# A change to a kernel

A Trainium2 kernel in raw Bass. Each change is traced through the code before it is run; then its result is given, and at the end why.

## The inputs

From the reference program:

~~~python
D_MODEL = 1024
BATCH = 1
SEQ = 2048
DEPTH = 1
DEC_BATCH = 8
DEC_SEQ = 8
PAST_LEN = 4096
PAGE_SIZE = 128
SSM_WIDTH = D_MODEL // 2
SSM_GROUP = 16
N_SSM_GROUPS = SSM_WIDTH // SSM_GROUP
SSM_STATE = 64
ATTN_WIDTH = D_MODEL - SSM_WIDTH
HEAD_DIM = 64
N_HEADS = ATTN_WIDTH // HEAD_DIM
N_KV_HEADS = 2
GQA = N_HEADS // N_KV_HEADS
KV_WIDTH = N_KV_HEADS * HEAD_DIM
IN_WIDTH = SSM_WIDTH + ATTN_WIDTH + 2 * KV_WIDTH
WINDOW = 128
BLOCK = 128
NUM_BUCKETS = 32
MAX_DISTANCE = 128
N_EXPERT_GROUPS = 4
EXPERTS_PER_GROUP = 4
N_EXPERTS = N_EXPERT_GROUPS * EXPERTS_PER_GROUP
TOP_K = 2
D_EXPERT = 256
N_MOD = 6
EPS = 1e-6
NEG_INF = -1e30
kernel_name = "hymba_s5_swa_sink_hmoe_decode_step"
~~~

The reference program's inputs, by name, type and shape:

~~~text
x_prompt: float32 [1, 2048, 1024]
x_sample: float32 [8, 8, 1024]
cache_k: float32 [1, 8, 128, 2, 64]
cache_v: float32 [1, 8, 128, 2, 64]
state_ssm_re: float32 [1, 8, 32, 64]
state_ssm_im: float32 [1, 8, 32, 64]
c_prompt: float32 [1, 1024]
c_sample: float32 [8, 1024]
rel_bias_table: float32 [32, 8]
w_ada: float32 [1, 1024, 6144]
b_ada: float32 [1, 6144]
g_pre_mix: float32 [1, 1024]
g_post_mix: float32 [1, 1024]
g_pre_ffn: float32 [1, 1024]
g_post_ffn: float32 [1, 1024]
w_in: float32 [1, 1024, 1280]
ssm_lam_re: float32 [1, 32, 64]
ssm_lam_im: float32 [1, 32, 64]
ssm_log_dt: float32 [1, 32]
ssm_b_re: float32 [1, 32, 64, 16]
ssm_b_im: float32 [1, 32, 64, 16]
ssm_c_re: float32 [1, 32, 16, 64]
ssm_c_im: float32 [1, 32, 16, 64]
ssm_d: float32 [1, 512]
w_glu: float32 [1, 512, 512]
b_glu: float32 [1, 512]
attn_sinks: float32 [1, 8]
g_ssm_out: float32 [1, 512]
g_attn_out: float32 [1, 512]
w_out: float32 [1, 1024, 1024]
w_group_router: float32 [1, 1024, 4]
b_group_router: float32 [1, 4]
w_expert_router: float32 [1, 1024, 4, 4]
b_expert_router: float32 [1, 4, 4]
w_exp_gate: float32 [1, 16, 1024, 256]
w_exp_up: float32 [1, 16, 1024, 256]
w_exp_down: float32 [1, 16, 256, 1024]
~~~

## The kernel

This version passes the check below. Parts that the changes do not touch are left out, as marked.

~~~python
import math
from contextlib import ExitStack
import numpy as np
import concourse.bass as bass
from concourse import mybir
F32 = mybir.dt.float32
F32R = mybir.dt.float32r
BF16 = mybir.dt.bfloat16
I32 = mybir.dt.int32
U32 = mybir.dt.uint32
ALU = mybir.AluOpType
ACT = mybir.ActivationFunctionType
AX = mybir.AxisListType
P = 128
D = 1024
KD = D // P
# ... lines 17 to 30 left out
WIN = 128
NBUCKET = 32
NH, NKV, GQ = 8, 2, 4
NE, EPG, NEG_ = 16, 4, 4
# ... lines 35 to 37 left out
class Semaphores:
# ... lines 39 to 42 left out
    def get(self, name):
        self.held.append(self.nc.alloc_semaphore(name=name))
# ... lines 45 to 58 left out
    def sb(self, name, shape, dt=F32):
        return self.stack.enter_context(self.nc.sbuf_tensor(f"{self.tag}_{name}", shape, dt))
# ... lines 61 to 66 left out
class Routing:
    def place(self, nc, area, at):
        self.area, self.at = area, at
# ... lines 70 to 75 left out
    def constants(self, s):
        self.first_gu = [s.sem(f"first_gu{e}") for e in range(NSL)]
        self.x2_stored, self.hn_stored = s.sem("x2_stored"), s.sem("hn_stored")
        self.rc, self.before = (s.stack.enter_context(s.nc.sbuf_tensor(f"route_{n}", [P, w], F32, side="right")) for n, w in (("rc", RCW), ("before", P)))
# ... lines 80 to 85 left out
class Steps:
    def __init__(self, eng, sem):
        self.eng, self.sem, self.base, self.n = eng, sem, 0, 0
    def then(self, ins):
        ins.then_inc(self.sem, 1)
        self.n += 1
        self.eng.wait_ge(self.sem, self.base + self.n)
    def mark(self, ins):
        ins.then_inc(self.sem, 1)
        self.n += 1
# ... lines 96 to 124 left out
def front(nc, T, top, cT):
    with Stage(nc, top, "fr") as s:
# ... lines 127 to 149 left out
        ident, junk = s.sb("ident", [P, P]), s.sb("junk", [P, D], BF16)
# ... lines 151 to 164 left out
        ps_t, ps_m, ps_x = s.ps("ps_t", [P, 2, 512]), s.ps("ps_m", [P, 3, 512]), s.ps("ps_x", [P, 3, 512])
# ... lines 166 to 176 left out
        squared, meaned, rooted, rstd_ready = (s.sem(n) for n in ("squared", "meaned", "rooted", "rstd"))
        hn_ready, t_done, moved_a, moved_v = s.sem("hn_ready"), s.sem("t_done"), s.sem("moved_a"), s.sem("moved_v")
        mm_done, out_a, out_v = s.sem("mm_done"), s.sem("out_a"), s.sem("out_v")
        reduced, sins, step, pstep, e_ready, singles = (s.sem(n) for n in ("reduced", "sins", "step", "pstep", "e_ready", "singles"))
# ... lines 181 to 276 left out
        def _(pool):
# ... lines 278 to 284 left out
            for h in range(2):
                at = 64 + 32 * h
# ... lines 287 to 536 left out
        def _(dve):
# ... lines 538 to 540 left out
            def ts(out, a, s1, s2, o1, o2):
                then(vec.tensor_scalar(out, a, s1, s2, o1, o2))
            def tt(out, a, b, op):
                then(vec.tensor_tensor(out, a, b, op))
# ... lines 545 to 568 left out
            def move(t):
                for h in range(2):
                    part = slice(4 * h, 4 * h + 4)
# ... lines 572 to 823 left out
        self.tab, self.neg, self.hot = s.sb("tab", [NBUCKET + 1, NH]), s.sb("neg", [NBUCKET + 1, COPIES, NH]), s.sb("hot", [NBUCKET + 1, BW])
# ... lines 825 to 849 left out
        sb = held.sb
        self.ident, self.sink, self.bias = sb("ident", [P, P]), sb("sink", [P, NH]), sb("bias", [P, NH, 2 * WIN])
# ... lines 852 to 872 left out
        sb = s.sb
# ... lines 874 to 892 left out
        for r, part in enumerate(("re", "im")):
# ... lines 894 to 901 left out
def s5(nc, T, top, cT, first, proj_stored):
    with Stage(nc, top, "s5") as s:
        ident, swap = first.ident, s.sb("swap", [P, P])
# ... lines 905 to 921 left out
        states, y_done, yT_ready, y_flipped, y_out = (s.sem(n) for n in ("states", "y_done", "yT_ready", "y_flipped", "y_out"))
        turned, added, g_ready, a_ready, b_ready, h_ready = (s.sem(n) for n in ("turned", "added", "g_ready", "a_ready", "b_ready", "h_ready"))
# ... lines 924 to 996 left out
        def _(act):
            C = nc.scalar.activation
# ... lines 999 to 1191 left out
RG = 32
PIECES = 4
class MixingWeights:
    def __init__(self, held, plan):
        sb = held.sb
# ... lines 1197 to 1199 left out
        at = -(-held.nc.sbuf_base // 32) * 32
# ... lines 1201 to 1209 left out
        sb = held.sb
        self.y, self.at, self.z2 = sb("y", [P, 2, SW]), sb("at", [P, 2, AW]), sb("z2", [P, 2, SW])
# ... lines 1212 to 1258 left out
        sb = s.sb
# ... lines 1260 to 1263 left out
def attention(nc, T, top, mw, first, early, staging):
# ... lines 1265 to 1267 left out
    with Stage(nc, top, "at") as s:
        ident, bias, sink, qk = first.ident, first.bias, first.sink, first.qk
# ... lines 1270 to 1283 left out
        ps_s, ps_q, ps_t, ps_o = s.ps("ps_s", [P, 4, 512]), s.ps("ps_q", [P, 512]), s.ps("ps_t", [P, 2, 512]), s.ps("ps_o", [P, 512])
# ... lines 1285 to 1422 left out
        def _(dve):
# ... lines 1424 to 1431 left out
            def minima(p, half):
# ... lines 1433 to 1443 left out
                else:
                    k0 = WIN * blocks_of(ORDER[p])[0]
                    dve.wait_ge(sunk, 1)
                    for h in HEADS[half]:
                        at = h % 2 * 2 * WIN
# ... lines 1449 to 1518 left out
        def _(pe):
# ... lines 1520 to 1550 left out
            def scores(p, half):
# ... lines 1552 to 1562 left out
                else:
                    t = ORDER[p]
                    k0 = WIN * blocks_of(t)[0]
                    for g in range(2):
                        for kv in range(NKV):
                            rows, h = slice(kv * HD, (kv + 1) * HD), kv * GQ + 2 * half + g
                            at = g * 2 * WIN
# ... lines 1570 to 1572 left out
            def turn(p, half):
# ... lines 1574 to 1583 left out
                else:
                    for n, h in enumerate(HEADS[half]):
                        for k in blocks_of(ORDER[p]):
                            at = (n % 2 * 2 + k) * P
# ... lines 1588 to 1645 left out
def mixing(nc, T, top, m, lg, plan, ident):
    with Stage(nc, top, "mx") as s:
        w_rt, b_glu, g_s, g_a, mod = m.w_rt, m.b_glu, m.g_s, m.g_a, m.mod
        y, at, x = m.y, m.at, s.sb("x", [P, 2, D])
# ... lines 1650 to 1659 left out
        ps_t, ps_g, ps_m, ps_z = s.ps("ps_t", [P, 2, 512]), s.ps("ps_g", [P, 512]), s.ps("ps_m", [P, 2, D]), s.ps("ps_z", [P, 512])
# ... lines 1661 to 1663 left out
        S = {n: s.sem(n) for n in names}
        blk = s.block()
        HALF = NPT // 2
        LAST = NT - 1
# ... lines 1668 to 1673 left out
        def run(eng, step, pairs=HALF - 1):
# ... lines 1675 to 1749 left out
        def _(pool):
            nc.gpsimd.memset(half[:, :], -0.5).then_inc(S["halved"], 1)
            pool.wait_ge(S["halved"], 1)
            def power(u, src, col, n, scales, part, ready):
                pool.wait_ge(S[src], u.t + 1)
                pool.sem_inc(S["passed"], 1)
                a = st[:, u.par, :]
                for m, c in enumerate(scales):
                    last = nc.gpsimd.tensor_scalar(a[:, col + m:col + m + 1], a[:, col + m:col + m + 1], c, EPS, ALU.mult, ALU.add)
                    last.then_inc(S[part], 1)
                pool.wait_ge(S[part], u.t * len(scales) + len(scales))
# ... lines 1761 to 1775 left out
        def _(act):
# ... lines 1777 to 1783 left out
            def square_attn(u):
                A(j4[:, :], at[:, u.par, :], ACT.Square, accum_out=st[:, u.par, 5:6]).then_inc(S["ss5"], 1)
# ... lines 1786 to 1832 left out
            for n in ("sq_ready", "th1_ready"):
                act.sem_inc(S[n], 2)
# ... lines 1835 to 1842 left out
            end = Tile(0, LAST)
            act.dma_start(x2v[:, LAST:LAST + 1, :], x[:, end.par, :].unsqueeze(1)).then_inc(plan.x2_stored, 16)
            act.wait_ge(S["hn_ready"], NT)
            act.dma_start(hnv[:, LAST:LAST + 1, :], hn[:, end.par, :].unsqueeze(1)).then_inc(plan.hn_stored, 16)
# ... lines 1847 to 1850 left out
        def _(dve):
# ... lines 1852 to 1860 left out
            def move_z(u, hi=zT[:, :, :], lo=z_lo[:, :, :]):
                dve.wait_ge(S["z_hi"], u.t + 1)
                vec.tensor_tensor(lo, ps_z[:, :].rearrange("p (k n) -> p k n", k=4), hi.bitcast(F32), ALU.subtract).then_inc(S["z_moved"], 1)
            def move_h(u):
                for h in range(2):
                    part = slice(4 * h, 4 * h + 4)
                    dve.wait_ge(S["h_moved_a"], u.t * 2 + h + 1)
                    vec.tensor_tensor(h_lo[:, part, :], ps_t[:, h, :].rearrange("p (k n) -> p k n", k=4), hT[:, part, :].bitcast(F32),
                                      ALU.subtract).then_inc(S["h_moved_v"], 1)
# ... lines 1870 to 1876 left out
            def norms(u):
                dve.wait_ge(S["r34"], u.t + 1)
                vec.scalar_tensor_tensor(hc[:, u.par, 0:SW], o4[:, :], st[:, u.par, 6:7], g_s[:, :], ALU.mult, ALU.mult)
                vec.scalar_tensor_tensor(hc[:, u.par, SW:], at[:, u.par, :], st[:, u.par, 7:8], g_a[:, :], ALU.mult, ALU.mult).then_inc(S["hc_ready"], 1)
# ... lines 1881 to 1928 left out
            for n, k in (("z_ready", 1), ("glu_used", 1), ("mix_used", 2), ("lg_used", 1), ("g_step", 2), ("w_ready", 2)):
                dve.sem_inc(S[n], k)
# ... lines 1931 to 1952 left out
        def _(pe):
# ... lines 1954 to 1992 left out
            def route(u):
# ... lines 1994 to 1996 left out
                for k in range(KD):
                    at = k % 4 * RG
# ... lines 1999 to 2026 left out
            end = Tile(0, LAST)
# ... lines 2028 to 2037 left out
NWHOLE, NPAIR = 38, 5
# ... lines 2039 to 2041 left out
NSL = 3
# ... lines 2043 to 2054 left out
MAGIC_R = 12582912.0
RC = {}
# ... lines 2057 to 2072 left out
def moe(nc, T, top, lg, plan_in):
    E16 = [P, NT, NE]
    with Stage(nc, top, "ex") as s:
        rc, before = plan_in.rc, plan_in.before
# ... lines 2077 to 2079 left out
        wd_hi, ident = s.sb("wd_hi", [P, 2, D], F32R), s.sb("ident", [P, P])
        own = lambda name, at, shape, dt=F32: nc.alloc_sbuf_tensor_at(f"ex_{name}", shape, dt, offset=at)
        at = -(-nc.sbuf_base // 32) * 32
        x_lo_odd = s.sb("x_lo_odd", [P, KD, P], F32R)
        before_h, ones_h, A = own("before_h", at, [P, P], BF16), own("ones_h", at + 256, [P, P], BF16), own("A", at + 512, E16, BF16)
        f17 = {n: own(n, at + 1088 + k * 96, [P, NT]) for k, n in enumerate(("mg", "gp", "m1", "m2", "e2", "den", "top1"))}
        f68 = {n: own(n, at + 1760 + k * 288, [P, NT, 4]) for k, n in enumerate(("ohg", "eq", "ex", "sel", "tmp", "oh1", "oh2"))}
        plan_in.fence(s)
        s.sb("gap", [P, 16])
        nt, end, begin = s.sb("nt", [P, NE]), s.sb("end", [P, NE]), s.sb("begin", [P, NE])
        sd, st_, sp_ = (s.sb(n, [P, 2 * NT]) for n in ("sd", "stau", "srow"))
        tail = s.sb("tail", [P, NT, 4])
# ... lines 2092 to 2098 stand in the diff
        wgu, wd = plan_in.wgu, plan_in.wd
        x, at_xT = s.sb("x", [P, U, D + 4]), -(-nc.sbuf_base // 32) * 32
        xT = [s.sb(f"xT{n}", [P, KD, P], F32R) for n in range(2)]
        xT_whole = [own(f"xT_whole{n}", at_xT + n * KD * P * 4, [P, KD, P]) for n in range(2)]
        at_x_lo = -(-nc.sbuf_base // 32) * 32
# ... lines 2104 to 2108 left out
        wd_lo, a_hi, a_lo = (s.sb(n, [P, 2, k], F32R) for n, k in (("wd_lo", D), ("a_hi", P), ("a_lo", P)))
        wd_spare = [own("wd_spare0", at_wd_hi, [P, 2, D]), own("wd_spare1", at_row5, [P, 2, D])]
        aT = own("aT", at_row5 + 2 * D * 4, [P, 2, P])
        at_lo = -(-nc.sbuf_base // 32) * 32
        w_lo = s.sb("w_lo", [P, 2, KD * 2 * DE], F32R)
# ... lines 2114 to 2120 stand in the diff
        cmp_h = o_all[0:1, 0:2 * NHALF * NE].rearrange("p (a h e) -> p a h e", a=2, e=NE)
        hits = [o_all[:, a:a + (NT * NTILE + 1) // 2].bitcast(BF16)[:, 0:NT * NTILE].rearrange("p (t n) -> p t n", n=NTILE) for a in (6 * TE, 2 * TE)]
        sumt, slot = o_all[:, 4 * TE:5 * TE].rearrange("p (e t) -> p e t", t=NT), o_all[:, 5 * TE:6 * TE].rearrange("p (t e) -> p t e", e=NE)
        ps_t, ps_h, ps_a, ps_o = s.ps("ps_t", [P, 2, 512]), s.ps("ps_h", [P, 2, 512]), s.ps("ps_a", [P, 512]), s.ps("ps_o", [P, D])
        G2 = wd[:, 4 * D:6 * D].rearrange("p (n d) -> p n d", d=D)
        spare_hi, spare_lo = (nc.alloc_sbuf_tensor_at(f"ex_spare{n}", [P, 8, D], F32, offset=at) for n, at in enumerate((at_hi, at_lo)))
        x2_first, row5 = own("x2_first", at_x_lo, [P, D]), own("row5", at_row5, [P, 768])
        x2_of = lambda t: x2_first[:, :] if t < 1 else spare_hi[:, t - 1, :] if t < 5 else spare_lo[:, t - 5, :] if t < 9 else wgu[:, (t - 9) * D:(t - 8) * D]
        w5 = lambda k: wd[:, k * D:(k + 1) * D] if k < 6 else w5_rest[:, k - 6, :]
        bias5, gain5, c5 = row5[:, 0:256], row5[:, 256:512], row5[:, 512:768].rearrange("p (k n) -> p k n", k=KD)
        norm, eps = s.sb("norm", [P, NT, 3]), s.sb("eps", [P, 1])
# ... lines 2132 to 2138 stand in the diff
        C = {n: rc[:, a:a + w] for n, (a, w) in RC.items()}
        half = lambda n: slice(0, NT) if n == 0 else slice(NT, 2 * NT)
        blk = s.block()
        for n in range(U):
# ... lines 2143 to 2149 left out
        for e in range(NSL):
# ... lines 2151 to 2156 left out
        LAST = NT - 1
# ... lines 2158 to 2172 left out
        def _(sp):
            w_row5 = T["w_ada"][0, :, 5 * D:6 * D].rearrange("(k p) n -> p k n", p=P)
            sp.sem_inc(S["gu", 0], 32)
            sp.sem_inc(S["d", 0], 16)
            sp.dma_start(ident[:, :], T["ident"]).then_inc(S["ident_in"], 16)
            sp.dma_start(wd[:, :].rearrange("p (k n) -> p k n", n=D), w_row5[:, 0:6, :]).then_inc(S["w5_in"], 16)
            sp.dma_start(c5, T["cT"].rearrange("p (k n) -> p k n", k=KD)).then_inc(S["w5_in"], 16)
            plan_in.load_first(sp, T, range(NSL - 1, NSL))
            sp.wait_ge(plan_in.hn_stored, 16)
            sp.dma_start(w5_rest[:, :, :], w_row5[:, 6:8, :]).then_inc(S["w5_in"], 16)
            sp.wait_ge(S["mm5"], 1)
            for e in range(NSL):
                sp.dma_start(d_slots[:, e, :, :], dv[:, e, :, :]).then_inc(S["first_d", e], 16)
            def store_row5():
                sp.wait_ge(S["row5"], 1)
                for a in range(4):
                    sp.dma_start(T["mods"][:, 5, a * 256:(a + 1) * 256], bias5[32 * a:32 * a + NRW, :]).then_inc(S["out5"], 16)
            sp.wait_ge(S["planned"], 1)
            def expert(t):
                e = sp.value_load(plan[0:1, 0, bass.ds(t, 1)], min_val=0, max_val=NE - 1)
                fresh = sp.value_load(plan[0:1, 1, bass.ds(t, 1)], min_val=0, max_val=1)
                return e, fresh, sp.value_load(plan[0:1, 2, bass.ds(t, 1)], min_val=0, max_val=NSL - 1)
            def gate_up_weights(t, n):
                e, fresh, slot = expert(t)
                sp.wait_ge(S["w_split"], t * PARTS + PARTS)
                for half, view in enumerate((gv, uv)):
                    sp.dma_start(gu_slots[:, bass.ds(slot, 1), half, :], view[:, bass.ds(e, 1), :], cond=fresh).then_inc(S["gu", n], 16)
            def down_weights(t, n):
                e, fresh, slot = expert(t)
                sp.wait_ge(S["d_done"], t + 1)
                sp.dma_start(d_slots[:, bass.ds(slot, 1), :, :], dv[:, bass.ds(e, 1), :, :], cond=fresh).then_inc(S["d", n], 16)
# ... lines 2204 to 2224 left out
            def half_gate_up(step, side):
                ring = GU_RING[side]
                e, there = half_expert(step, side, side == 0 and 1 <= step < ring)
                if step >= ring:
                    sp.wait_ge(S["gu_done"], NWHOLE + step - ring + 1)
                elif side or step == 0:
                    sp.wait_ge(S["w_split"], (NWHOLE + NSL) * PARTS)
                else:
                    sp.wait_ge(S["gu_done"], NWHOLE - 1 if step < 3 else NWHOLE)
                for half, view in enumerate((gv, uv)):
                    sp.dma_start(gu_of(step, side)[:, half, :].unsqueeze(1), view[:, bass.ds(e, 1), :], **there).then_inc(S["half_gu", side, step % ring], 16)
            def half_down(step, side):
                ring = D_RING[side]
                e, there = half_expert(step, side, side == 0 and 1 <= step < ring)
                if step >= ring:
                    sp.wait_ge(S["d_done"], NSL + NWHOLE + step - ring + 1)
                elif side or step == 0:
                    sp.wait_ge(S["d_split"], 2 * NWHOLE)
                else:
                    sp.wait_ge(S["d_done"], NSL + NWHOLE)
                sp.dma_start(d_of(step, side).unsqueeze(1), dv[:, bass.ds(e, 1), :, :], **there).then_inc(S["half_d", side, step % ring], 16)
            def load_x2_past(step, tiles):
                sp.wait_ge(S["gu_done"], NWHOLE + step + 1)
# ... lines 2248 to 2253 left out
            sp.wait_ge(S["halved"], 1)
# ... lines 2255 to 2285 left out
            sp.wait_ge(S["d_done"], NSL + NTILE)
            sp.wait_ge(S["out5"], 4 * 16)
            sp.dma_start(G2[:, 0, :], mod_row(T, 5)).then_inc(S["G2_in"], 16)
            sp.wait_ge(S["st_even"], (EVEN + 1) * 16)
            sp.wait_ge(S["st_odd"], (ODD + 1) * 16)
            for t in range(NT):
                load_f(t)
                if t == 8:
                    for b in range(DB):
                        sp.dma_start(G2[b * DT:(b + 1) * DT, 1, :], mod_row(T, 5, 1 + b, DT)).then_inc(S["G2_samples"], 16)
            sp.wait_ge(S["y_out"], NT * 16)
        @blk.gpsimd
        def _(pool):
            pool.dma_start(free[0:16, 0:2], T["rconst"][0:16, 0:2]).then_inc(S["st_even"], 16)
            pool.dma_start(free[0:16, 2:4], T["rconst"][0:16, 2:4]).then_inc(S["st_odd"], 16)
            nc.gpsimd.memset(row5[:, 0:512], 0.0).then_inc(S["cleared5"], 1)
            pool.wait_ge(S["cleared5"], 1)
            for a in range(4):
# ... lines 2304 to 2309 stand in the diff
            chain = Steps(pool, S["weighed"])
            def weigh(t):
                n = t % U
                pool.wait_ge(S["x", n], (t // U + 1) * 16)
                chain.then(nc.gpsimd.tensor_scalar(eq2[:, :], x[:, n, D + 2:], C["place"][:, t:t + 1], None, ALU.is_equal))
                chain.then(nc.gpsimd.tensor_tensor(wt2[:, :], eq2[:, :], x[:, n, D:D + 2], ALU.mult))
                nc.gpsimd.tensor_tensor(wt[:, n:n + 1], wt2[:, 0:1], wt2[:, 1:2], ALU.add).then_inc(S["wt_ready"], 1)
            def gather(t):
                pool.indirect_dma_start(x[:, t % U, :], None, T["hn2"], bass.IndirectOffsetOnAxis(rows[:, t:t + 1], 0)).then_inc(S["x", t % U], 16)
            def store(t):
# ... lines 2320 to 2322 left out
                pool.indirect_dma_start(T["acc"], bass.IndirectOffsetOnAxis(to[:, t:t + 1], 0), o[:, t % 2, :], None, compute_op=ALU.add).then_inc(sem("st", t % 2), 16)
            def refill(t):
                pool.wait_ge(S["x_flipped"], t + 1)
# ... lines 2326 to 2331 left out
            pool.wait_ge(S["to_ready"], 1)
# ... lines 2333 to 2340 left out
            for n, t in enumerate(BY_POOL):
                pool.wait_ge(S["x2", t], 16)
                pool.wait_ge(S["gained"], n + 1)
                nc.gpsimd.tensor_tensor(f_of(t), f_of(t), x2_of(t), ALU.add).then_inc(S["y_pool"], 1)
        @blk.scalar
        def _(act):
            act.sem_inc(S["o_out_a"], 2)
            A = nc.scalar.activation
            act.wait_ge(S["de"], 1)
            A(f68["ex"][:, :, :], f68["ex"][:, :, :], ACT.Exp).then_inc(S["exped"], 1)
            act.wait_ge(S["de"], 2)
            A(f17["e2"][:, :], f17["e2"][:, :], ACT.Exp).then_inc(S["exped"], 1)
            def move_x(t, par):
                act.wait_ge(S["x_flipped"], t + 1)
                for h in range(2):
                    A(xT[par][:, 4 * h:4 * h + 4, :], ps_t[:, h, :].rearrange("p (k n) -> p k n", k=4), ACT.Copy).then_inc(S["x_moved_a"], 1)
            def round_w(t, par, parts, slot):
                for c in parts:
                    A(w_hi[:, par, c * PW:(c + 1) * PW], wgu[:, bass.ds(slot * (KD * 2 * DE) + c * PW, PW)], ACT.Copy).then_inc(S["w_rounded"], 1)
# ... lines 2360 to 2362 left out
            def gate(t, par):
                act.wait_ge(S["gu_done"], t + 1)
                A(th[:, :], ps_h[:, par, 0:DE], ACT.Tanh, scale=0.5).then_inc(S["th_ready"], 1)
# ... lines 2366 to 2368 left out
            def round_d(t, n, q, slot):
                act.wait_ge(S["d", n], q * 16 + 16)
                for k in range(2):
                    A(wd_hi[:, k, :], wd[:, bass.ds(slot * (2 * D) + k * D, D)], ACT.Copy).then_inc(S["d_rounded"], 1)
            def slot_of(t):
                return act.value_load(plan[0:1, 2, bass.ds(t, 1)], min_val=0, max_val=NSL - 1)
            def out(t, par, q):
                act.wait_ge(S["d_done"], t + NSL + 1)
# ... lines 2377 to 2381 left out
            act.wait_ge(S["tailed"], 1)
            act.dma_start(T["hn2"].rearrange("(n p) d -> p n d", p=P)[:, :, D:], tail[:, :, :]).then_inc(S["tail_out"], 16)
            act.wait_ge(plan_in.x2_stored, 16)
            for n in range(2):
                act.wait_ge(S["hit"], n + 1)
                if n == 0:
                    for t in range(NT):
                        last = A(Tq[:, t, 1, :], hits[0][:, t, :], ACT.Copy, scale=float(t))
                    last.then_inc(S["tiled"], 1)
                A(Tq[:, half(n), 0, :], hits[n], ACT.Copy, scale=C["q"]).then_inc(S["numbered"], 1)
            move_x(0, 0)
            act.wait_ge(S["planned"], 1)
# ... lines 2394 to 2423 left out
            def move_x_whole(t):
                act.wait_ge(S["x_flipped"], t + 1)
                for h in range(2):
                    A(xT_whole[t % 2][:, 4 * h:4 * h + 4, :], ps_t[:, h, :].rearrange("p (k n) -> p k n", k=4), ACT.Copy).then_inc(S["x_moved_a"], 1)
# ... lines 2428 to 2439 left out
            act.wait_ge(S["eps_set"], 1)
            A(norm[:, 0, 1:2], eps[:, :], ACT.Sqrt).then_inc(S["warm"], 1)
            act.wait_ge(S["warm"], 1)
            act.wait_ge(S["x_moved_a"], 2 * NTILE)
            act.wait_ge(S["G2_in"], 16)
            A(ps_gain, G2[:, 0, :], ACT.Copy).then_inc(S["gain_moved"], 1)
            def root(t):
                R = rows_of(t)
                act.wait_ge(S["f", t], 16)
                A(junk[R, :], f_of(t)[R, :], ACT.Square, accum_out=norm[R, t, 0:1]).then_inc(S["summed"], 1)
                act.wait_ge(S["summed"], t + 1)
                A(norm[R, t, 1:2], norm[R, t, 0:1], ACT.Sqrt, scale=1.0 / D, bias=eps[R, :]).then_inc(S["rooted"], 1)
            def store_y(t):
                if t in BY_POOL:
                    act.wait_ge(S["y_pool"], BY_POOL.index(t) + 1)
                else:
                    act.wait_ge(S["y_ready"], BY_DVE.index(t) + 1)
                dst = T["o_y_sample"].rearrange("b t d -> (b t) d") if t == LAST else yv[:, t, :]
                act.dma_start(dst, f_of(t)[rows_of(t), :]).then_inc(S["y_out"], 16)
# ... lines 2459 to 2465 left out
        def _(dve):
            vec = nc.vector
            dve.sem_inc(S["w_split"], NSL * PARTS)
            chain = Steps(dve, S["step"])
            tt = lambda o, a, b, op: chain.then(vec.tensor_tensor(o, a, b, op))
            ts = lambda o, a, x, y, p, q: chain.then(vec.tensor_scalar(o, a, x, y, p, q))
            red = lambda o, a, op: chain.then(vec.tensor_reduce(o, a, AX.X, op))
# ... lines 2473 to 2482 left out
            vec.memset(eps[:, :], EPS).then_inc(S["eps_set"], 1)
# ... lines 2484 to 2487 left out
            vec.tensor_tensor(ex[:, :, :], gl, over4(mg), ALU.subtract).then_inc(S["de"], 1)
            dve.wait_ge(S["de"], 1)
# ... lines 2490 to 2495 left out
            vec.tensor_tensor(e2, m2, m1, ALU.subtract).then_inc(S["de"], 1)
            dve.wait_ge(S["de"], 2)
# ... lines 2498 to 2502 left out
            vec.tensor_tensor(A[:, :, :], OH[:, 0, :, :], OH[:, 1, :, :], ALU.add).then_inc(S["hot"], 1)
            dve.wait_ge(S["exped"], 2)
# ... lines 2505 to 2510 left out
            dve.wait_ge(S["counted"], 1)
            counts = prod[:, 1, :, :].rearrange("p t e -> p (t e)").rearrange("p (e t) -> p e t", e=NE)
            chain.then(vec.tensor_copy(counts, ps_c.rearrange("p (t e) -> p e t", t=NT)))
            chain.then(vec.tensor_tensor_scan(sumt[:, :, :].rearrange("p e t -> p (e t)"), C["keep"], counts.rearrange("p e t -> p (e t)"), 0.0, ALU.mult, ALU.add))
            ts(nt[:, :], sumt[:, :, NT - 1], 1.0 / P, (HROWS - 1.0) / P - 0.5 + 0.5 / P, ALU.mult, ALU.add)
            ts(nt[:, :], nt[:, :], MAGIC_R, None, ALU.add, ALU.bypass)
            chain.then(vec.scalar_tensor_tensor(nt[:, :], nt[:, :], -MAGIC_R, C["least"], ALU.add, ALU.max))
            chain.mark(vec.scalar_tensor_tensor(odd[:, :], nt[:, :], -float(P), sumt[:, :, NT - 1], ALU.mult, ALU.add))
            chain.then(vec.tensor_tensor_scan(end[:, :], ones16[:, :], nt[:, :], 0.0, ALU.mult, ALU.add))
            ts(odd[:, :], odd[:, :], 0.5, None, ALU.is_ge, ALU.bypass)
            chain.then(vec.tensor_tensor_scan(odd_end[:, :], ones16[:, :], odd[:, :], 0.0, ALU.mult, ALU.add))
            ts(begin[:, 0:1], end[:, NE - 1:NE], odd_end[:, NE - 1:NE], -float(NWHOLE), ALU.add, ALU.add)
            ts(begin[:, :], odd_end[:, :], begin[:, 0:1], None, ALU.is_gt, ALU.bypass)
            tt(begin[:, :], begin[:, :], odd[:, :], ALU.mult)
# ... lines 2525 to 2530 stand in the diff
            chain.then(vec.tensor_scalar(top_row[:, :], end[:, NE - 1:NE].broadcast_to([P, NE]), float(P), float(SPLIT_AT), ALU.mult, ALU.max))
            chain.then(vec.tensor_tensor_scan(odd_end[:, :], ones16[:, :], odd[:, :], 0.0, ALU.mult, ALU.add))
            chain.mark(vec.tensor_tensor(top_row[:, :], top_row[:, :], end_row[:, :], ALU.subtract))
            tt(odd_at[:, :], odd_end[:, :], odd[:, :], ALU.subtract)
            chain.mark(vec.scalar_tensor_tensor(odd_at[:, :], odd_at[:, :], float(HROWS), top_row[:, :], ALU.mult, ALU.add))
            tt(sumt[:, :, :], sumt[:, :, :], counts, ALU.subtract)
            tt(sumt[:, :, :], sumt[:, :, :], begin[:, :].unsqueeze(2).broadcast_to([P, NE, NT]), ALU.add)
            tt(slot[:, :, :], sumt[:, :, :].rearrange("p e t -> p t e"), ps_r.rearrange("p (t e) -> p t e", t=NT), ALU.add)
            beyond, by_tile = prod[:, 0, :, :], lambda a: a[:, :].unsqueeze(1).broadcast_to([P, NT, NE])
            tt(beyond, slot[:, :, :], by_tile(end_row), ALU.is_ge)
# ... lines 2541 to 2551 left out
            dve.sem_inc(S["tailed"], 1)
# ... lines 2553 to 2556 left out
            chain.then(vec.scalar_tensor_tensor(sp_[:, :], st_[:, :], -float(P), sd[:, :], ALU.mult, ALU.add))
            wide_t, wide_p = [P, NT, NTILE], [P, NT, P]
            for n in range(2):
                vec.tensor_tensor(hits[n], st_[:, half(n)].unsqueeze(2).broadcast_to(wide_t), C["tau"].unsqueeze(1).broadcast_to(wide_t), ALU.is_equal).then_inc(S["hit"], 1)
            dve.wait_ge(plan_in.x2_stored, 16)
            dve.wait_ge(S["hit"], 2)
            vec.tensor_tensor(Tq[:, half(1), 1, :], hits[1], C["tile"][:, half(1)].unsqueeze(2).broadcast_to(wide_t), ALU.mult).then_inc(S["tiled_late"], 1)
            for n in range(2):
                vec.tensor_tensor(Pm[:, half(n), :], sp_[:, half(n)].unsqueeze(2).broadcast_to(wide_p), C["iota"].unsqueeze(1).broadcast_to(wide_p), ALU.is_equal).then_inc(S["matched"], 1)
            def split_w(t, par, parts, slot):
                for c in parts:
# ... lines 2568 to 2601 stand in the diff
                    dve.wait_ge(S["x_moved_a"], t * 2 + h + 1)
                    vec.tensor_tensor(x_lo[par][:, part, :], ps_t[:, h, :].rearrange("p (k n) -> p k n", k=4), xT[par][:, part, :].bitcast(F32),
                                      ALU.subtract).then_inc(S["x_moved_v"], 1)
            def split_d(t, slot):
                dve.wait_ge(S["a_moved"], t + 1)
                vec.scalar_tensor_tensor(a_lo[:, :, :], ps_a[:, 0:2 * P].rearrange("p (k n) -> p k n", k=2), 0.5, a_hi[:, :, :].bitcast(F32), ALU.mult, ALU.subtract).then_inc(S["a_split"], 1)
                for k in range(2):
                    dve.wait_ge(S["d_rounded"], t * 2 + k + 1)
                    vec.tensor_tensor(wd_lo[:, k, :], wd[:, bass.ds(slot * (2 * D) + k * D, D)], wd_hi[:, k, :].bitcast(F32), ALU.subtract).then_inc(S["d_split"], 1)
            def slot_of(t):
                return dve.value_load(plan[0:1, 2, bass.ds(t, 1)], min_val=0, max_val=NSL - 1)
            split_w(0, 0, range(1, PARTS), 0)
            def plan_halves():
                wide_h = [1, NHALF, NE]
                expert_h, there, rest = (eh[:, n, :] for n in range(3))
                past = top_row[0:1, 0:1]
# ... lines 2618 to 2627 left out
                ts(expert_h, expert_h, NE - 1.0, None, ALU.min, ALU.bypass)
                ts(there, rest, -1.0, 2.0 * NE, ALU.mult, ALU.add)
                ts(there, there, 1.0, None, ALU.min, ALU.bypass)
                vec.tensor_copy(plan_h[:, :, :], eh[:, 0:2, :]).then_inc(S["halved"], 1)
                dve.wait_ge(S["halved"], 1)
            def gate(t, n):
                par = n % 2
                dve.wait_ge(S["th_ready"], t + 1)
                vec.scalar_tensor_tensor(sg[:, :], th[:, :], 1.0, ps_h[:, par, 0:DE], ALU.add, ALU.mult).then_inc(S["sg_ready"], 1)
                dve.wait_ge(S["sg_ready"], t + 1)
# ... lines 2638 to 2643 stand in the diff
            split_w(1, 1, range(PARTS // 2, PARTS), slot_of(1))
            dve.wait_ge(S["consts5"], 8 * 16)
            vec.tensor_tensor(bias5, ps_h[:, 1, 0:256], bias5, ALU.add).then_inc(S["mod5"], 1)
            dve.wait_ge(S["mod5"], 1)
            vec.tensor_tensor(bias5, bias5, gain5, ALU.mult).then_inc(S["row5"], 1)
# ... lines 2649 to 2652 left out
            dve.wait_ge(S["out5"], 4 * 16)
# ... lines 2654 to 2672 left out
            def finish(t):
                R = rows_of(t)
                dve.wait_ge(S["rooted"], t + 1)
                vec.reciprocal(norm[R, t, 2:3], norm[R, t, 1:2]).then_inc(S["rstd"], 1)
                dve.wait_ge(S["rstd"], t + 1)
                gain = G2[R, 1, :] if t == LAST else ps_gain
                if t in BY_POOL:
                    vec.scalar_tensor_tensor(f_of(t), f_of(t), norm[R, t, 2:3], gain, ALU.mult, ALU.mult).then_inc(S["gained"], 1)
                    return
                vec.scalar_tensor_tensor(ps_f[R, :], f_of(t)[R, :], norm[R, t, 2:3], gain, ALU.mult, ALU.mult).then_inc(S["g_ready"], 1)
                dve.wait_ge(S["g_ready"], BY_DVE.index(t) + 1)
                if t >= NKEPT:
                    dve.wait_ge(S["x2", t], 16)
                vec.tensor_tensor(f_of(t)[R, :], ps_f[R, :], x2_of(t)[R, :], ALU.add).then_inc(S["y_ready"], 1)
            dve.wait_ge(S["gain_moved"], 1)
            for t in range(NT):
                if t == LAST:
                    dve.wait_ge(S["G2_samples"], DB * 16)
                finish(t)
        @blk.tensor
        def _(pe):
            pe.sem_inc(S["d_done"], NSL)
            pe.wait_ge(S["hot"], 1)
# ... lines 2696 to 2701 stand in the diff
                pe.wait_ge(S["numbered"], n + 1)
                for i in range(half(n).start, half(n).stop):
                    last = nc.tensor.matmul(ps_i, Pm[:, i, :], Tq[:, i, :, :].rearrange("p a n -> p (a n)"), start=(i == 0), stop=(i == 2 * NT - 1))
            last.then_inc(S["turned"], 1)
            pe.wait_ge(S["w5_in"], 3 * 16)
# ... lines 2707 to 2709 left out
            last.then_inc(S["mm5"], 1)
            x_columns = lambda n, k: x[:, n, 0:D].rearrange("p (c k) -> p k c", k=KD)[:, k, :]
            def flip_x(t, n, q, first=False):
                pe.wait_ge(S["x", n], q * 16 + 16)
                if not first:
                    pe.wait_ge(S["x_moved_v"], t * 2)
# ... lines 2716 to 2728 stand in the diff
                    last = nc.tensor.transpose(ps_a[:, k * P:(k + 1) * P], a[:, k * P:(k + 1) * P], ident[:, :])
                last.then_inc(S["a_flipped"], 1)
            def down(t):
                pe.wait_ge(S["a_moved"], t + 1)
                pe.wait_ge(S["a_split"], t + 1)
                pe.wait_ge(S["d_split"], t * 2 + 2)
                for c in range(2):
                    at = slice(c * 512, (c + 1) * 512)
                    pe.wait_ge(S["o_out_a"], t * 2 + c + 1)
                    for k in range(2):
                        last = three_products(nc, ps_o[:, at], a_hi[:, k, :], a_lo[:, k, :], wd_hi[:, k, at], wd_lo[:, k, at], k == 0, k == 1)
                last.then_inc(S["d_done"], 1)
            def steps(t0, i, n):
                for k in range(1, n + 1):
                    gate_up(t0 + k, k % U)
# ... lines 2744 to 2753 stand in the diff
            with pe.Fori(0, NWHOLE // U - 1) as i:
                steps(i * U, i, U)
            def flip_x_whole(t):
                pe.wait_ge(S["x", t % U], (t // U + 1) * 16)
                pe.wait_ge(*((S["x_moved_v"], t * 2) if t == NWHOLE else (S["x_moved_a"], t * 2)))
                for k in range(KD):
                    last = nc.tensor.transpose(ps_t[:, k // 4, k % 4 * P:(k % 4 + 1) * P], x_columns(t % U, k), ident[:, :])
                last.then_inc(S["x_flipped"], 1)
            def gate_up_halves(t):
                pe.wait_ge(S["x_moved_a"], t * 2 + 2)
                step = t - NWHOLE
# ... lines 2765 to 2770 left out
                last.then_inc(S["gu_done"], 1)
            def down_halves(t):
# ... lines 2773 to 2776 left out
                for c in range(2):
                    at = slice(c * 512, (c + 1) * 512)
# ... lines 2779 to 2811 left out
def hybrid_layer(nc, T):
# ... lines 2813 to 2815 left out
    with Semaphores(nc) as top, Stage(nc, None, "kept") as kept, Stage(nc, top, "route") as route:
        lg = kept.sb("lg", [P, NT, NR])
        with Semaphores(nc) as late, Stage(nc, late, "held") as held:
# ... lines 2819 to 2823 left out
            with Stage(nc, late, "mw") as weights:
                plan = Routing()
# ... lines 2826 to 2857 left out
~~~

## The check

Each version is built for the chip and then run in the instruction-level simulator with its race detector on. The run must end, and the outputs must be finite and agree with the reference within bounds. A version can fail by a data race, a semaphore race, a deadlock, NaN or inf, wrong values, a read of memory that it has not written, or a refusal by the build. The simulator fills memory that was never written with NaN and refuses most reads of bytes that still belong to an earlier tile.

## Change 1, to the kernel above

~~~diff
--- before.py
+++ after.py
@@ -2092,7 +2092,8 @@
         wts, sf = (tail[:, :, 2 * n:2 * n + 2].rearrange("p t k -> p k t") for n in range(2))
         rowf, none, rows, to = s.sb("rowf", [P, NTILE]), s.sb("none", [P, NTILE]), s.sb("rows", [P, NTILE], U32), s.sb("to", [P, NTILE], U32)
         eq2, wt2, wt = s.sb("eq2", [P, 2]), s.sb("wt2", [P, 2]), s.sb("wt", [P, U])
-        et, plan = s.sb("et", [1, 4, NWHOLE]), s.sb("plan", [1, 3, NWHOLE], I32)
+        plan = s.sb("plan", [1, 3, NWHOLE], I32)
+        listed, both = s.sb("listed", [P, 3, NE]), s.sb("both", [P, 2, NE])
         eh, plan_h = s.sb("eh", [1, 3, NHALF]), s.sb("plan_h", [1, 2, NHALF], I32)
         used, odd, odd_end, odd_at, end_row, top_row = (s.sb(n, [P, NE]) for n in ("used", "odd", "odd_end", "odd_at", "end_row", "top_row"))
         ones16 = s.sb("ones16", [P, NE])
@@ -2114,7 +2115,6 @@
         w5_rest = nc.alloc_sbuf_tensor_at("ex_w5_rest", [P, 2, D], F32, offset=at_lo + KD * 2 * DE * 4)
         gates = s.sb("gates", [P, 3 * DE])
         th, sg, a = (gates[:, n * DE:(n + 1) * DE] for n in range(3))
-        cmp = gates[0:1, 0:NWHOLE * NE].rearrange("p (t e) -> p t e", e=NE)
         o, free = plan_in.o, s.sb("free", [16, 4])
         o_all, TE = o[:, :, :].rearrange("p n d -> p (n d)"), NT * NE
         OH, prod = (o_all[:, n * 2 * TE:(n + 1) * 2 * TE].rearrange("p (k t e) -> p k t e", k=2, e=NE) for n in range(2))
@@ -2132,7 +2132,7 @@
         f_of = lambda t: spare_hi[:, t + 4, :] if t < 4 else spare_lo[:, t, :] if t < 8 else wgu[:, t * D:(t + 1) * D] if t < 12 else x[:, t - 12, 0:D] if t < 16 else wd[:, 2 * D:3 * D]
         ps_gain, ps_f = (a[:, :, :].rearrange("p n d -> p (n d)") for a in (ps_t, ps_h))
         junk = wd[:, 3 * D:4 * D]
-        names = ("halved G2_in G2_samples eps_set warm tailed hit tiled tiled_late numbered tail_out weighed wt_ready to_ready summed rooted rstd gained gain_moved y_pool g_ready y_ready y_out cleared5 consts5 w5_in mm5 mod5 row5 out5 ident_in step de exped hot counted planned matched turned rows_ready x_flipped x_moved_a x_moved_v w_rounded w_split d_rounded d_split a_split gu_done th_ready "
+        names = ("halved ended listing listed spread_out G2_in G2_samples eps_set warm tailed hit tiled tiled_late numbered tail_out weighed wt_ready to_ready summed rooted rstd gained gain_moved y_pool g_ready y_ready y_out cleared5 consts5 w5_in mm5 mod5 row5 out5 ident_in step de exped hot counted planned matched turned rows_ready x_flipped x_moved_a x_moved_v w_rounded w_split d_rounded d_split a_split gu_done th_ready "
                  "sg_ready a_ready a_flipped a_moved d_done o_out_a st_even st_odd").split()
         S = {n: s.sem(n) for n in names}
         ps_r, ps_c, ps_i = ps_o[:, 0:NT * NE], ps_o[:, 512:512 + NT * NE], ps_a[:, 0:2 * NTILE]
@@ -2304,6 +2304,35 @@
                 q = slice(a * 256, (a + 1) * 256)
                 pool.dma_start(bias5[32 * a:32 * a + NRW, :], T["b_ada"][:, 5 * D + a * 256:5 * D + (a + 1) * 256].partition_broadcast(NRW)).then_inc(S["consts5"], 16)
                 pool.dma_start(gain5[32 * a:32 * a + NRW, :], T["g_post_ffn"][:, q].partition_broadcast(NRW)).then_inc(S["consts5"], 16)
+            def list_tiles():
+                steps = Steps(pool, S["listing"])
+                tt = lambda o, a, b, op: nc.gpsimd.tensor_tensor(o, a, b, op)
+                ts = lambda o, a, x, y, p, q: nc.gpsimd.tensor_scalar(o, a, x, y, p, q)
+                past, order, before_it = (listed[:, n, :] for n in range(3))
+                steps.mark(ts(both[:, 0, :], end[:, :], end[:, NE - 1:NE], None, ALU.is_lt, ALU.bypass))
+                steps.mark(ts(both[:, 1, :], nt[:, :], 0.5, None, ALU.is_ge, ALU.bypass))
+                steps.mark(ts(past, end[:, :], C["q"], None, ALU.is_lt, ALU.bypass))
+                steps.then(ts(before_it, end[:, :], 1.0, C["q"], ALU.add, ALU.is_lt))
+                steps.then(tt(both[:, 0, :], both[:, 0, :], both[:, 1, :], ALU.mult))
+                steps.mark(tt(order, past, both[:, 0, :], ALU.mult))
+                steps.then(tt(before_it, before_it, both[:, 0, :], ALU.mult))
+                for n in (8, 4, 2, 1):
+                    steps.then(tt(listed[:, :, 0:n], listed[:, :, 0:n], listed[:, :, n:2 * n], ALU.add))
+                expert, at, last_at, fresh, far, third = past[:, 0:1], order[:, 0:1], before_it[:, 0:1], order[:, 1:2], past[:, 2:3], before_it[:, 1:2]
+                steps.mark(ts(expert, expert, NE - 1.0, None, ALU.min, ALU.bypass))
+                steps.mark(ts(third, at, 1.0 / NSL, 0.5 / NSL - 0.5, ALU.mult, ALU.add))
+                steps.mark(ts(far, at, 1.0 - NSL, None, ALU.add, ALU.bypass))
+                steps.then(ts(fresh, at, last_at, None, ALU.is_gt, ALU.bypass))
+                steps.mark(ts(third, third, MAGIC_R, None, ALU.add, ALU.bypass))
+                steps.then(tt(past[:, 3:4], expert, at, ALU.subtract))
+                steps.mark(ts(third, third, -MAGIC_R, None, ALU.add, ALU.bypass))
+                steps.then(ts(far, far, past[:, 3:4], 0.5, ALU.max, ALU.is_ge))
+                steps.mark(ts(third, third, -float(NSL), None, ALU.mult, ALU.bypass))
+                steps.then(tt(fresh, fresh, far, ALU.mult))
+                steps.then(tt(third, third, at, ALU.add))
+            pool.wait_ge(S["ended"], 1)
+            list_tiles()
+            pool.sem_inc(S["listed"], 1)
             pool.wait_ge(plan_in.hn_stored, 16)
             pool.wait_ge(S["tail_out"], 16)
             pool.wait_ge(S["rows_ready"], 1)
@@ -2525,6 +2554,7 @@
             chain.mark(vec.tensor_tensor(odd[:, :], odd[:, :], begin[:, :], ALU.subtract))
             tt(nt[:, :], nt[:, :], begin[:, :], ALU.add)
             chain.then(vec.tensor_tensor_scan(end[:, :], ones16[:, :], nt[:, :], 0.0, ALU.mult, ALU.add))
+            dve.sem_inc(S["ended"], 1)
             tt(begin[:, :], end[:, :], nt[:, :], ALU.subtract)
             ts(begin[:, :], begin[:, :], float(P), None, ALU.mult, ALU.bypass)
             chain.mark(vec.tensor_scalar(end_row[:, :], end[:, :], float(P), None, ALU.mult))
@@ -2568,34 +2598,19 @@
                     dve.wait_ge(S["w_rounded"], t * PARTS + c + 1)
                     vec.tensor_tensor(w_lo[:, par, c * PW:(c + 1) * PW], wgu[:, bass.ds(slot * (KD * 2 * DE) + c * PW, PW)],
                                       w_hi[:, par, c * PW:(c + 1) * PW].bitcast(F32), ALU.subtract).then_inc(S["w_split"], 1)
+            dve.wait_ge(S["spread_out"], 1)
+            vec.tensor_copy(plan[:, :, :], ps_t[0:1, 0, 0:3 * NWHOLE].rearrange("p (a t) -> p a t", a=3)).then_inc(S["planned"], 1)
             split_w(0, 0, range(1), 0)
+            dve.wait_ge(S["planned"], 1)
             dve.wait_ge(S["turned"], 1)
             chain.then(vec.tensor_copy(rowf[:, :], ps_i[:, NTILE:]))
             chain.then(vec.scalar_tensor_tensor(rowf[:, :], rowf[:, :], float(P), ps_i[:, 0:NTILE], ALU.mult, ALU.add))
             vec.tensor_scalar(rows[:, :], rowf[:, :], -1.0, 0.0, ALU.add, ALU.max).then_inc(S["rows_ready"], 1)
             by_expert = lambda a: a[0:1, :].unsqueeze(1)
-            tt(cmp[:, :, :], C["tau"][0:1, 0:NWHOLE].unsqueeze(2).broadcast_to([1, NWHOLE, NE]), by_expert(end).broadcast_to([1, NWHOLE, NE]), ALU.is_ge)
-            ts(none[:, :], rowf[:, :], 0.0, None, ALU.is_equal, ALU.bypass)
-            chain.then(vec.scalar_tensor_tensor(none[:, :], none[:, :], C["nowhere"], rowf[:, :], ALU.mult, ALU.add))
-            vec.tensor_scalar(to[:, :], none[:, :], -1.0, None, ALU.add).then_inc(S["to_ready"], 1)
-            expert, fresh, slot_w, order = (et[:, n, :] for n in range(4))
-            red(expert, cmp[:, :, :], ALU.add)
-            ts(expert, expert, NE - 1.0, None, ALU.min, ALU.bypass)
-            tt(used[0:1, :], end[0:1, :], end[0:1, NE - 1:NE].broadcast_to([1, NE]), ALU.is_lt)
-            chain.then(vec.scalar_tensor_tensor(used[0:1, :], nt[0:1, :], 0.5, used[0:1, :], ALU.is_ge, ALU.mult))
-            tt(cmp[:, :, :], cmp[:, :, :], by_expert(used).broadcast_to([1, NWHOLE, NE]), ALU.mult)
-            red(order, cmp[:, :, :], ALU.add)
-            chain.mark(vec.memset(fresh[:, 0:1], 0.0))
-            tt(slot_w, expert, order, ALU.subtract)
-            tt(fresh[:, 1:], order[:, 1:], order[:, 0:NWHOLE - 1], ALU.not_equal)
-            chain.then(vec.scalar_tensor_tensor(slot_w, order, 1.0 - NSL, slot_w, ALU.add, ALU.max))
-            chain.then(vec.scalar_tensor_tensor(fresh, slot_w, 0.5, fresh, ALU.is_gt, ALU.mult))
-            ts(slot_w, order, 1.0 / NSL, 0.5 / NSL - 0.5, ALU.mult, ALU.add)
-            ts(slot_w, slot_w, MAGIC_R, None, ALU.add, ALU.bypass)
-            ts(slot_w, slot_w, -MAGIC_R, None, ALU.add, ALU.bypass)
-            chain.then(vec.scalar_tensor_tensor(slot_w, slot_w, -float(NSL), order, ALU.mult, ALU.add))
-            vec.tensor_copy(plan[:, :, :], et[:, 0:3, :]).then_inc(S["planned"], 1)
-            dve.wait_ge(S["planned"], 1)
+            def targets():
+                ts(none[:, :], rowf[:, :], 0.0, None, ALU.is_equal, ALU.bypass)
+                chain.then(vec.scalar_tensor_tensor(none[:, :], none[:, :], C["nowhere"], rowf[:, :], ALU.mult, ALU.add))
+                vec.tensor_scalar(to[:, :], none[:, :], -1.0, None, ALU.add).then_inc(S["to_ready"], 1)
             def move_x(t, par):
                 for h in range(2):
                     part = slice(4 * h, 4 * h + 4)
@@ -2638,6 +2653,7 @@
                 dve.wait_ge(S["wt_ready"], t + 1)
                 vec.scalar_tensor_tensor(a[:, :], sg[:, :], wt[:, n:n + 1], ps_h[:, par, DE:], ALU.mult, ALU.mult).then_inc(S["a_ready"], 1)
             move_x(0, 0)
+            targets()
             dve.wait_ge(S["mm5"], 1)
             split_w(1, 1, range(PARTS // 2), slot_of(1))
             move_x(1, 1)
@@ -2696,6 +2712,11 @@
             a16 = A[:, :, :].rearrange("p t e -> p (t e)")
             nc.tensor.matmul(ps_r, before_h[:, :], a16, start=True, stop=True)
             nc.tensor.matmul(ps_c, ones_h[:, :], a16, start=True, stop=True).then_inc(S["counted"], 1)
+            pe.wait_ge(S["ident_in"], 16)
+            pe.wait_ge(S["listed"], 1)
+            for n, column in enumerate((listed[:, 0, 0:1], listed[:, 1, 1:2], listed[:, 2, 1:2])):
+                last = nc.tensor.matmul(ps_t[0:1, 0, n * NWHOLE:(n + 1) * NWHOLE], column, ident[:, 0:NWHOLE], start=True, stop=True)
+            last.then_inc(S["spread_out"], 1)
             for n in range(2):
                 pe.wait_ge(S["matched"], n + 1)
                 pe.wait_ge(S["tiled_late" if n else "tiled"], 1)
@@ -2716,13 +2737,14 @@
                 for k in range(KD):
                     last = nc.tensor.transpose(ps_t[:, k // 4, k % 4 * P:(k % 4 + 1) * P], x_columns(n, k), ident[:, :])
                 last.then_inc(S["x_flipped"], 1)
-            def gate_up(t, n):
+            def gate_up(t, n, part=range(KD)):
                 pe.wait_ge(S["x_moved_v"], t * 2 + 2)
                 pe.wait_ge(S["w_split"], (t + NSL + 1) * PARTS)
                 halves = [w[:, n % 2, :].rearrange("p (h m) -> p h m", h=2) for w in (w_hi, w_lo)]
-                for k in range(KD):
+                for k in part:
                     last = three_products(nc, ps_h[:, n % 2, :], xT[n % 2][:, k, :], x_lo[n % 2][:, k, :], by_k(halves[0], k), by_k(halves[1], k), k == 0, k == KD - 1)
-                last.then_inc(S["gu_done"], 1)
+                if part.stop == KD:
+                    last.then_inc(S["gu_done"], 1)
             def flip_a(t):
                 pe.wait_ge(S["a_ready"], t + 1)
                 for k in range(2):
@@ -2744,10 +2766,11 @@
                     flip_x(t0 + k + 2, (k + 2) % U, i + (k + 2) // U)
                     down(t0 + k - 1)
                     flip_a(t0 + k)
-            pe.wait_ge(S["ident_in"], 16)
+            pe.wait_ge(S["planned"], 1)
             flip_x(0, 0, 0, True)
+            gate_up(0, 0, range(KD // 2))
             flip_x(1, 1, 0)
-            gate_up(0, 0)
+            gate_up(0, 0, range(KD // 2, KD))
             flip_x(2, 2, 0)
             flip_a(0)
             pe.wait_ge(S["mod5"], 1)
~~~

### Trace

1. Diff inventory, in order.
 - SBUF: `et` [1,4,38] goes. `listed` [P,3,16] and `both` [P,2,16] arrive.
 - The `cmp` view on `gates` goes.
 - Semaphores `ended`, `listing`, `listed`, `spread_out` are added.
 - Pool: `list_tiles()` sits between the `consts5` DMAs and the `hn_stored` wait.
 - DVE: `sem_inc(S["ended"], 1)` after the second scan into `end`.
 - DVE: the partition-0 planning block is replaced by a copy from `ps_t`; `targets()` moves behind `move_x(0, 0)`.
 - PE: three matmuls into bank 0 of `ps_t`.
 - PE: `gate_up` gains `part`; its first half runs before `flip_x(1, 1, 0)`; `planned` is waited for before `flip_x(0, ...)`.

2. Inputs of `list_tiles`. The second scan into `end` is a `chain.then`, so the DVE sequencer has waited for its completion before `sem_inc(ended)`. `nt` was waited for by the `tt` before it. The marks in that chain are counted too. Pool waits `ended >= 1`. Printed DVE lines after it only read `nt` and `end`, and the old block still read them much later, so they keep their values. Both hold the same row on all 128 partitions, because they derive from the `ones_h` matmul; `end_row` is already used on all partitions.

3. What is `C["q"]`: p or p+1? `rowf` is tile*128 + q, `rows` is `rowf - 1`, and `rowf == 0` means no row. Hence q = p+1. Old test: `tau >= end`, that is end <= t. New test: end < t+1, the same for integers. `before_it`: end + 1 < t+1, that is end <= t-1, the test for the previous tile. The off-by-one suspicion ends there.

4. Values. Both tests are multiplied by (end < last end) * (nt >= 0.5), the old `used`. The sum over n = 8, 4, 2, 1 folds 16 columns into column 0; each output 0:n is disjoint from n:2n, and each step is a `then`.
 - t=0: `at` = 0 and `last_at` = 0 (a used expert has end >= 1), so `fresh` = 0, as the old memset gave.
 - Later tiles: `at > last_at` equals `not_equal`, since the count never falls.
 - `far` = max(at-2, expert-at) >= 0.5 equals the old > 0.5 on integers.
 - `third`: at=2 gives 0.333, rounds to 0; at=3 gives 0.667, rounds to 1; then at - 3*that gives 2 and 0. Same slot formula.
 - t=37 reads q=38 on partition 37. Partitions 38 to 127 hold finite counts too.

5. Are marked writes read too soon on Pool? `Steps.then` waits for base+n with the marks counted.
 - `both`, `past`, `before_it`: all four are covered by the first `then`.
 - `order` is marked and covered by the `before_it` step before the folding.
 - `expert`, `third`, `far` are covered by the `fresh` step. The +MAGIC is covered by the `past[:, 3:4]` step, the -MAGIC by the `far` step, the -NSL product by the `fresh * far` step, and the sum is itself a `then`.
 Scratch columns: fresh is order[1], far past[2], expert-at past[3], third before_it[1]; none overlaps a live column 0. All accesses stay within their own partition, so no Q7 core reads another core's partitions. `sem_inc(listed)` follows the last wait.

6. Legality. All Pool operands are SBUF fp32; pointer scalars are [P,1]. Pool already runs `tensor_scalar` with `C["place"]` and `is_equal`. No PSUM operand is on Pool.

7. Do the early Pool writes hit memory of the mixing stage whose stores are still in flight? `list_tiles` runs before `hn_stored` and `x2_stored` are waited for. In allocation order `listed` and `both` lie between `tail` and `odd ... top_row`. `tail` is complete at `tailed`, and the `odd`/`end_row` group is written before DVE waits for `x2_stored`. An 8 KiB mixing `x` cannot fit in the small gap between those early-written neighbours. The new writes are bracketed by ones already made early.

8. Space and shift. `et` gives back 608 B per partition; 192 + 128 = 320 B are taken, a net fall of 288 B. Later allocations slide down, `row5` among them, which Pool clears at the start. The placement lines (`at_row5`) and the `fence` body are left out, so whether the slide matters cannot be decided from print.

9. PE matmuls. lhsT `listed[:, 0, 0:1]` is [128,1], rhs `ident[:, 0:38]`; output [1,38] at columns 0, 38, 76, 114 fp32 in all, one bank. Each is a lone group with start=True; the Trainium skill's PSUM page says a `first_mm` clears bits and not data, so the earlier 38-column results survive. Values up to 15 times 1.0 plus finite zeros are exact. `ident_in` and `listed` are waited for. The column choice (expert 0/0, fresh 1/1, third 2/1) matches the old order expert, fresh, slot.

10. PSUM hazard on `ps_t`. DVE waits `spread_out`, copies partition 0 into int32 `plan`, and increments `planned`. The next PE write there is `flip_x(0)`, now behind `pe.wait_ge(S["planned"], 1)`. The two are separated. Earlier users of the bank: DVE passed `exped >= 2` before `ended`, so ACT had already issued and completed its mixing reads in FIFO order.

11. Deadlock through `listed`? PE `counted`, then DVE `ended`, then Pool `listed`, then PE `spread_out`, then DVE `planned`. DVE issues `matched` before it waits for `spread_out`; PE needs `matched` only after. Pool has just its own `cleared5` wait in front. There is no cycle. `rows_ready` follows `turned`, which needs ACT's `numbered`; neither `turned` nor `numbered` needs `planned`.

12. Split `gate_up`. The first half waits `x_moved_v >= 2` and `w_split >= 4*PARTS` before `flip_x(1)`. Formerly `flip_x(1)` itself waited `x_moved_v >= 2`, and DVE issues `move_x(0,0)` after `split_w(0, 0, range(1, PARTS), 0)`, so both conditions already preceded it. No new cycle. range(4).stop is 4, so there is no increment; range(4,8) increments `gu_done` once. k==0 starts in the first call, k==7 stops in the second; `flip_x(1)` writes `ps_t`, not `ps_h` bank 0. `flip_x(1)` overwrites `ps_t` after `x_moved_v >= 2`, as before.

13. `targets()` later. It reads `rowf`, complete through `chain.then`, and raises `to_ready`. DVE's `move_x(0,0)` ahead of it needs `gather(0)`. If Pool waited for `to_ready` before gathering, that would be a cycle. The initial gathers are in lines left out; `rows_ready` is waited for separately and earlier, and the `to` indices serve only `store`. Nothing printed shows a cycle.

14. Removed names. `et`, `cmp`, `expert`, `order` have no printed reader left; `plan_halves` uses `eh`, `cmp_h`, `top_row`. `used` is no longer written; its body lines are partly left out. The removed block's wait, `dve.wait_ge(planned)`, still stands before `slot_of`.

15. Weighing. No printed line yields a fault. The riskiest new access is the PE write of `ps_t` bank 0 with DVE's read of it, closed by `pe.wait_ge(S["planned"], 1)`. Remaining doubt lies in the 288-byte slide, the unseen gather order and unseen readers of `used`. The forecast is that the version should pass.

Verdict before the run: it passes the check (chance of passing: 77 in 100).

### Result

The version passed the check. It also gave the right result on a Trainium2 chip.

## Why change 1 passed

A near version failed with a data race:

~~~text
RaceCondition: Single-core race (core 0)
READ(ex_listed) without proper synchronization with prior op WRITE(ex_listed) which is Pool instruction #530, but this READ is only synchronized with Pool instructions through #529.
Prior Instruction I-11341 :  PL TensorScalarPtr wait:S[ex_listing]>=17 out=[dt.float32@ex_listed_set+33:[[48, 128], [1, 1]]] in=[dt.float32@ex_listed_set+33:[[48, 128], [1, 1]], -12582912] op0=AluOpType.add reverse0=False op1=AluOpType.bypass reverse1=False apply_transpose=False is_tensor_scalar_addr=False is_scalar_tensor_tensor=False is_tensor_tensor_scan=False negate_second_output=False  update:S[ex_listing]++1
[cut]
~~~

From that version to this one:

~~~diff
--- before.py
+++ after.py
@@ -2327,7 +2327,7 @@
                 steps.then(tt(past[:, 3:4], expert, at, ALU.subtract))
                 steps.mark(ts(third, third, -MAGIC_R, None, ALU.add, ALU.bypass))
-                steps.mark(ts(far, far, past[:, 3:4], 0.5, ALU.max, ALU.is_ge))
-                steps.then(ts(third, third, -float(NSL), None, ALU.mult, ALU.bypass))
-                steps.mark(tt(fresh, fresh, far, ALU.mult))
+                steps.then(ts(far, far, past[:, 3:4], 0.5, ALU.max, ALU.is_ge))
+                steps.mark(ts(third, third, -float(NSL), None, ALU.mult, ALU.bypass))
+                steps.then(tt(fresh, fresh, far, ALU.mult))
                 steps.then(tt(third, third, at, ALU.add))
             pool.wait_ge(S["ended"], 1)
~~~

The fragile place is the run of one-column updates in `list_tiles`. `Steps.mark` raises `listing` without waiting; only `Steps.then` waits, for the full count so far. Each read must therefore stand behind a `then` that is the write it needs or is issued after that write.

Counted through: `fresh` is update 15. The `+MAGIC_R` is 16, `past[:, 3:4]` is 17 (a `then`, wait 17), and the `-MAGIC_R` on `third` is 18, marked. That is the message's instruction: `wait:S[ex_listing]>=17`, constant -12582912, offset 33, which is `before_it[:, 1:2]`. In the near version `far` followed as a mark, so `ts(third, third, -float(NSL), ...)` issued with only 17 waited for. It read `third` while update 18 was unordered. The message as shown prints only the writer; in the near version's lines this product is the only instruction that reads `third` before a wait reaches 18.

Here `steps.then(ts(far, far, past[:, 3:4], 0.5, ALU.max, ALU.is_ge))` waits for 19, covering 18. The product, 20, is covered by `steps.then(tt(fresh, fresh, far, ALU.mult))`, wait 21, before `third + at`.

The deciding rule, that Pool program order alone does not order a dependent pair, comes from the message. The GPSIMD page warns only where another core wrote the partitions; here both operands start at partition 0 with 128 partitions. The near version on a chip: not run.

The trace in hindsight. Step 5 decided it: it placed "the -MAGIC by the `far` step" and the "-NSL product by the `fresh * far` step", the very waits the near version had misplaced. Step 15 ranked the `ps_t` write as riskiest, while the near failure lay in the marks of step 5. Step 8 rested on the unprinted `fence` body and `at_row5`, step 13 on unprinted gathers, and step 14 on partly unprinted bodies. The pass settles, for this program, that the 288-byte slide does no harm, that moving `targets()` closes no cycle, and that the missing write to `used` does not matter.

To carry over. When a chain of small Pool updates mixes marked and waited instructions, number every increment and check, for each read, that a wait issued before it reaches the number of the write it depends on, also where both touch the same column in place.
